# A change to a kernel

A Trainium2 kernel in raw Bass. Each change is traced through the code before it is run; then its result is given, and at the end why.

## The inputs

From the reference program:

~~~python
D_MODEL = 1024
BATCH = 1
SEQ = 256
DEPTH = 4
CTX_LEN = 256
GRID_W = 64
N_MIXERS = 3
EPS = 1e-6
NA_HEADS = 16
NA_HEAD_DIM = D_MODEL // NA_HEADS
NA_KH = 8
NA_KW = 16
NA_SCALE = NA_HEAD_DIM ** -0.5
RET_HEADS = 4
RET_QK_DIM = D_MODEL // RET_HEADS
RET_V_DIM = 2 * D_MODEL // RET_HEADS
RET_CHUNK = 128
ROPE_BASE = 10000.0
CONV_WIDTH = 31
FFN_HIDDEN = 2816
FFN_CONV_WIDTH = 3
N_NA_LAYERS = (DEPTH + 2) // 3
N_RET_LAYERS = (DEPTH + 1) // 3
N_CONV_LAYERS = DEPTH // 3
kernel_name = 'hybrid_na_retnet_conformer_dit'
F32 = jnp.float32
_drawn_inputs = setup_inputs
def setup_inputs(seed: int = 0) -> dict:
    key = jax.random.key(seed)
    ks = iter(jax.random.split(key, 48))
    D = D_MODEL
    def nrm(shape, scale):
        return jax.random.normal(next(ks), shape, F32) * scale
    base_logit = jnp.log(jnp.power(2.0, 5.0 + jnp.arange(RET_HEADS, dtype=F32)) - 1.0)
    return {
        'x': nrm((BATCH, SEQ, D), 1.0),
        'c': nrm((BATCH, D), 1.0),
        'ctx': nrm((BATCH, CTX_LEN, D), 1.0),
        'c_ctx': nrm((D,), 1.0),
        'ada_w': nrm((DEPTH, D, 6 * D), D ** -0.5),
        'ada_b': nrm((DEPTH, 6 * D), 0.02),
        'norm_mix': 1.0 + nrm((DEPTH, D), 0.1),
        'norm_ffn': 1.0 + nrm((DEPTH, D), 0.1),
        'na_w_qkv': nrm((N_NA_LAYERS, D, 3 * D), D ** -0.5),
        'na_w_o': nrm((N_NA_LAYERS, D, D), D ** -0.5),
        'na_q_gain': 1.0 + nrm((N_NA_LAYERS, NA_HEAD_DIM), 0.1),
        'na_k_gain': 1.0 + nrm((N_NA_LAYERS, NA_HEAD_DIM), 0.1),
        'na_rpb': nrm((N_NA_LAYERS, NA_HEADS, 2 * NA_KH - 1, 2 * NA_KW - 1), 0.1),
        'ret_w_q': nrm((N_RET_LAYERS, D, RET_HEADS * RET_QK_DIM), D ** -0.5),
        'ret_w_k': nrm((N_RET_LAYERS, D, RET_HEADS * RET_QK_DIM), D ** -0.5),
        'ret_w_v': nrm((N_RET_LAYERS, D, RET_HEADS * RET_V_DIM), D ** -0.5),
        'ret_w_g': nrm((N_RET_LAYERS, D, RET_HEADS * RET_V_DIM), D ** -0.5),
        'ret_w_o': nrm((N_RET_LAYERS, RET_HEADS * RET_V_DIM, D), (RET_HEADS * RET_V_DIM) ** -0.5),
        'ret_gn_gain': 1.0 + nrm((N_RET_LAYERS, RET_HEADS * RET_V_DIM), 0.1),
        'ret_decay_logit': base_logit + nrm((N_RET_LAYERS, 2, RET_HEADS), 0.1),
        'cv_w_pw1': nrm((N_CONV_LAYERS, D, 2 * D), D ** -0.5),
        'cv_b_pw1': nrm((N_CONV_LAYERS, 2 * D), 0.02),
        'cv_w_dw': nrm((N_CONV_LAYERS, CONV_WIDTH, D), CONV_WIDTH ** -0.5),
        'cv_b_dw': nrm((N_CONV_LAYERS, D), 0.02),
        'cv_ln_g': 1.0 + nrm((N_CONV_LAYERS, D), 0.1),
        'cv_ln_b': nrm((N_CONV_LAYERS, D), 0.02),
        'cv_w_pw2': nrm((N_CONV_LAYERS, D, D), D ** -0.5),
        'cv_b_pw2': nrm((N_CONV_LAYERS, D), 0.02),
        'ffn_w_up': nrm((DEPTH, D, 2 * FFN_HIDDEN), D ** -0.5),
        'ffn_w_dw': nrm((DEPTH, FFN_CONV_WIDTH, FFN_HIDDEN), FFN_CONV_WIDTH ** -0.5),
        'ffn_b_dw': nrm((DEPTH, FFN_HIDDEN), 0.02),
        'ffn_w_down': nrm((DEPTH, FFN_HIDDEN, D), FFN_HIDDEN ** -0.5),
    }
def setup_inputs(seed=0):
    import zlib
    import numpy as np
    out = dict(_drawn_inputs(seed))
    spreads = {}
    factors = {'na_q_gain': 4.091,
     'na_k_gain': 4.361,
     'na_rpb': 8.0,
     'cv_b_pw1': 8.0,
     'cv_b_dw': 8.0,
     'cv_ln_b': 8.0,
     'cv_b_pw2': 6.909,
     'ffn_b_dw': 3.375}
    for name, (base, spread) in spreads.items():
        noise = np.random.default_rng([zlib.crc32(name.encode()), seed]).standard_normal(out[name].shape)
        drawn = base * np.exp(spread * noise) if base else spread * noise
        out[name] = __import__('jax').numpy.asarray(drawn.astype(out[name].dtype))
    for name, factor in factors.items():
        out[name] = (out[name] * factor).astype(out[name].dtype)
    return out
~~~

## The kernel

This version passes the check below. Parts that the changes do not touch are left out, as marked.

~~~python
from contextlib import ExitStack
import numpy as np
import concourse.bass as bass
from concourse import mybir
F32 = mybir.dt.float32
F32R = mybir.dt.float32r
ALU = mybir.AluOpType
ACT = mybir.ActivationFunctionType
AX = mybir.AxisListType.X
P = 128
D = 1024
C = D // P
CTX = 256
SEQ = 256
T = CTX + SEQ
TB = T // P
DEPTH = 4
GRID_W = 64
EPS = 1e-6
ALL = slice(0, T)
CT = slice(0, CTX)
XT = slice(CTX, T)
NA_HEADS = 16
# ... lines 24 to 29 left out
RET_HEADS = 4
RET_QK = D // RET_HEADS
# ... lines 32 to 42 left out
GROUP = 8 * P
# ... lines 44 to 50 left out
class Step:
    def __init__(self, first, per=0, i=0):
        self.first, self.per, self.i = first, per, i
        self.slot = first % SLOTS
        self.n = first + per * i
        self.lap = first // SLOTS + (per // SLOTS) * i
    def ahead(self, k):
        return Step(self.first + k, self.per, self.i)
# ... lines 59 to 94 left out
        self.last = layer == DEPTH - 1
# ... lines 96 to 98 left out
        self.u0 = 8 * C if self.last else 0
        self.wide0 = 4 * C if self.last else 0
        per = 2 * len(self.blocks)
        self.ends = {n: (n // per, 0 if n % 8 == 3 and not self.last else 1) for n in range(3, self.n, 4)}
# ... lines 103 to 112 left out
def bodies(engine, count, unroll=False):
    if unroll:
        yield from range(count)
    else:
        with engine.Fori(0, count) as i:
            yield i
def peeled(engine, count):
    yield 0, True
    if count > 1:
        with engine.Fori(1, count) as i:
            yield i, False
def build(nc, x, ada, weights, ada_in, ada_bias, gain, na_gain, rpb, na_mask, rope, decay, dist, gn_gain,
# ... lines 125 to 127 left out
    with ctx:
        def sb(name, shape, dt=F32):
            return ctx.enter_context(nc.sbuf_tensor(name, shape, dt))
        def sem(name):
            return ctx.enter_context(nc.semaphore(name))
        X = sb("X", [P, C, T])
        Hhi = sb("Hhi", [P, C, T], F32R)
        Hlo = sb("Hlo", [P, C, T], F32R)
# ... lines 136 to 139 left out
        hb = sb("hb", [P, 2, T])
        total = sb("total", [P, T])
        square = sb("square", [P, 2, T])
        root = sb("root", [P, T])
# ... lines 144 to 146 left out
        rows = sb("rows", [P, 512])
        mod = sb("mod", [P, 2, 6 * C, 2])
        scale = sb("scale", [P, 2, C, 2])
        cfull = sb("cfull", [P, C, 2])
        csilu = sb("csilu", [P, C, QUAD])
        bias_ada = sb("bias_ada", [P, DEPTH, 6 * C])
        gains = sb("gains", [P, DEPTH, 2, C])
        qk_gain = sb("qk_gain", [P, 2, 2])
        mask = sb("mask", [P, GRID_W])
        cos_sin = sb("cos_sin", [P, 2, SEQ])
        logit = sb("logit", [P, 2 * RET_HEADS])
        small = sb("small", [P, 3, 2 * RET_HEADS])
        log_gamma = sb("log_gamma", [P, 2 * RET_HEADS])
        gn = sb("gn", [P, RET_VC])
        cvb = sb("cvb", [P, 6, C])
        cvf = sb("cvf", [P, C, CONV_W])
        fff = sb("fff", [P, DEPTH, FC, 4])
        one = sb("one", [P, P])
        one_head = sb("one_head", [P, P])
        ident = sb("ident", [P, P])
# ... lines 167 to 174 stand in the diff
        def region(*tensors):
            with ExitStack() as stack:
                return [stack.enter_context(nc.sbuf_tensor(n, s, dt)) for n, s, dt in tensors]
        RING = 2 * FC * T
        cv = hb
        ada_raw, = region(("ada_raw", [P, 16, GROUP], F32))
        Ghi, Glo = region(("Ghi", [P, FC, T], F32R), ("Glo", [P, FC, T], F32R))
        _, ada_ring = region(("ring_skip", [P, RING], F32), ("ada_ring", [P, 4, GROUP], F32))
        QK, V, rel, wide_pT = region(
            ("QK", [P, 2 * C, T], F32), ("V", [P, TB, D], F32), ("rel", [P, NA_HEADS, 6, GRID_W], F32),
            ("wide_pT", [P, 2, 2, TB, CTX], F32))
# ... lines 186 to 191 stand in the diff
        QKr, Vr, On, decay_t = region(
            ("QKr", [P, 2 * C, T], F32), ("Vr", [P, TB, 2 * D], F32), ("On", [P, TB, 2 * D], F32),
            ("decay_t", [P, 2, DIST_W], F32))
# ... lines 195 to 201 stand in the diff
            ("U", [P, 2, 2, CTX + 2 * CONV_PAD], F32), ("Uhi", [P, 2, 2, CTX + 2 * CONV_PAD], F32R),
            ("Ulo", [P, 2, 2, CTX + 2 * CONV_PAD], F32R), ("odd", [P, 2, T], F32), ("Wc", [P, C, T], F32),
            ("glu_s", [P, 2, T], F32), ("Dhi", [P, 2, PE_TAPS, P], F32R), ("Dlo", [P, 2, PE_TAPS, P], F32R),
            ("w_hi", [P, C, PE_TAPS], F32R), ("w_lo", [P, C, PE_TAPS], F32R), ("one_d", [P, P], F32))
        bank = [ctx.enter_context(nc.psum_tensor(f"bank{b}", [P, 512], F32)) for b in range(8)]
        first_ada = [sem(f"first_ada{s}") for s in range(16)]
        ada_loaded = [sem(f"ada_loaded{s}") for s in range(4)]
# ... lines 209 to 216 left out
        tile_free = sem("tile_free")
# ... lines 218 to 246 left out
        exped = sem("exped")
        p_turned = sem("p_turned")
# ... lines 249 to 251 left out
        inverted = sem("inverted")
        p_scaled = sem("p_scaled")
# ... lines 254 to 256 left out
        mask_made = sem("mask_made")
        ret_scored = sem("ret_scored")
        weighted = sem("weighted")
        ret_out = sem("ret_out")
# ... lines 261 to 294 left out
        FREE0 = 4
# ... lines 296 to 325 left out
        block = ctx.enter_context(nc.Block())
        @block.sync
        def _(sp):
# ... lines 329 to 376 left out
            sp.wait_ge(tile_free, FREE0 + last["down_tile"] + C)
# ... lines 378 to 380 left out
        def _(pool):
            g = nc.gpsimd
            def clear_total(r, tok):
                if r:
                    pool.wait_ge(norm_summed, upto(r - 1, XT))
                g.memset(total[:, tok], 0.0).then_inc(sum_step, 1)
            def add_square(r, nth, c, tok):
                g.tensor_tensor(square[:, c % 2, tok], X[:, c, tok], X[:, c, tok], ALU.mult).then_inc(sum_step, 1)
                pool.wait_ge(sum_step, sum_first(r) + 2 + 2 * nth)
                g.tensor_tensor(total[:, tok], total[:, tok], square[:, c % 2, tok], ALU.add).then_inc(sum_step, 1)
            def after_residual(r, tile0, tok):
                clear_total(r, tok)
                whole = C - 1 - (HALVED[r] == 2)
                for c in range(whole):
                    pool.wait_ge(tile_free, FREE0 + tile0 + 1 + c)
                    add_square(r, c, c, tok)
                if whole == C - 2:
                    pool.wait_ge(ctx_added, ctx_first(r) + 1)
                    add_square(r, whole, whole, CT)
                    pool.wait_ge(tile_free, FREE0 + tile0 + 1 + whole)
                    add_square(r, whole + 1, whole, XT)
            def pairs_staged(layer):
# ... lines 403 to 406 left out
                some = NA_HEADS // 2
                for half in range(2):
                    if half:
                        pool.wait_ge(rel_ready, 2 * j + 1)
                    for par in range(2):
                        for a in range(6):
                            at = (j * NA_HEADS + some * half) * RPB_H * RPB_W + (a + 5 - par) * RPB_W - 48
                            src = bass.AP(rpb.tensor, at, [[1, GRID_W], [RPB_H * RPB_W, some], [1, GRID_W]])
                            dst = rel_in[:, :, :].rearrange("p (h a) k -> p h a k", a=6)
                            g.dma_start(dst[64 * par:64 * par + 64, :, a, :], src).then_inc(rel_loaded, 16)
# ... lines 417 to 419 left out
                    g.tensor_tensor(rel[:, some * half:some * (half + 1), :, :].rearrange("p h a k -> p (h a) k"),
                                    rel_in[:, :, ::-1],
                                    mask[:, None, :].to_broadcast([P, some * 6, GRID_W]), ALU.add)\
                        .then_inc(rel_ready, 1)
                pool.wait_ge(rel_ready, 2 * j + 2)
# ... lines 425 to 433 stand in the diff
            clear_total(0, ALL)
            for c in range(C - 1):
                add_square(0, c, c, ALL)
            for layer, p in enumerate(layers):
                r = 2 * layer
                if layer % 3 == 0:
                    pairs_staged(layer)
                    out_tile = p["mix_tile"] + 24
                elif layer % 3 == 1:
                    def add(dst, a0, b0):
                        return g.tensor_tensor(dst, decay_t[:, 0, a0:a0 + CTX], decay_t[:, 1, b0:b0 + CTX], ALU.add)
                    for h in range(RET_HEADS):
                        if h:
                            pool.wait_ge(mask_made, 6 * h)
                        else:
                            pool.wait_ge(rope_step, 17)
                        g.dma_start(decay_t[:, :, :], dist).then_inc(dist_loaded, 16)
# ... lines 451 to 460 stand in the diff
                    for t in (U, Uhi, Ulo):
                        g.memset(t[:, :, :, 0:CONV_PAD].bitcast(F32), 0.0).then_inc(pads_cleared, 1)
                        g.memset(t[:, :, :, CTX + CONV_PAD:].bitcast(F32), 0.0).then_inc(pads_cleared, 1)
                    out_tile = p["mix_tile"] + 16
                after_residual(r + 1, out_tile, norm_tokens(layer, 1))
                if layer < DEPTH - 1:
                    after_residual(r + 2, p["down_tile"], ALL)
        @block.tensor
        def _(pe):
            t = nc.tensor
            def three(dst, st, w, hi, lo, start, stop):
                t.matmul(dst, Whi[:, st.slot, w], hi, start=start, stop=False)
                t.matmul(dst, Whi[:, st.slot, w], lo, start=False, stop=False)
                return t.matmul(dst, Wlo[:, st.slot, w], hi, start=False, stop=stop)
            def three_moving(dst, st, w, hi, lo, start, stop):
                t.matmul(dst, hi, Whi[:, st.slot, w], start=start, stop=False)
                t.matmul(dst, lo, Whi[:, st.slot, w], start=False, stop=False)
                return t.matmul(dst, hi, Wlo[:, st.slot, w], start=False, stop=stop)
            def tile(index, static, groups, hi, lo, tok, ready=None):
                pe.wait_ge(tile_free, index + 1)
                dst, k, count = bank[static % 4], 0, sum(n for _, n in groups)
                for st, n in groups:
                    pe.wait_ge(lo_split, st.n + 1)
                    for q in range(n):
                        if ready:
                            pe.wait_ge(ready[0], ready[1] + k + 1)
                        last = three(dst[:, tok], st, slice(P * q, P * q + P), hi[:, k, tok], lo[:, k, tok],
                                     k == 0, k == count - 1)
                        k += 1
                    last.then_inc(weights_used, 1)
            def two_tiles(index, steps, tok, ready):
                pe.wait_ge(tile_free, index + 2)
# ... lines 493 to 500 left out
            def three_tiles(index, steps, ready, r):
# ... lines 502 to 506 left out
                pe.wait_ge(tile_free, index + 2)
# ... lines 508 to 517 left out
                pe.wait_ge(tile_free, index + 3)
# ... lines 519 to 528 left out
            def last_halves(index, tiles, groups, hi, lo, r):
                for m in tiles:
                    pe.wait_ge(tile_free, index + m + 1)
# ... lines 532 to 567 left out
            def norm_sum(r, tok):
                pe.wait_ge(sum_step, sum_first(r + 1) - (2 if tok == CT and HALVED[r] == 2 else 0))
# ... lines 570 to 582 left out
            def tokens_major(first, count, tile0):
                for i, peeled_off in peeled(pe, count // 2):
                    for y in range(2):
                        for b in range(TB):
                            if not peeled_off:
                                pe.wait_ge(tile_free, tile0 + b + 1 + TB * (y - 1) + 2 * TB * i)
                            elif V_BANKS[y][b] < 4:
                                pe.wait_ge(tile_free, tile0 + V_BANKS[y][b] + 1)
# ... lines 591 to 600 left out
            def na(layer, p):
# ... lines 602 to 613 left out
                            three_tiles(p["mix_tile"], steps[:3], p["mix_ready"], 2 * layer)
# ... lines 615 to 617 left out
                                tile(p["mix_tile"] + k, m, [(steps[m], C)], Hhi, Hlo, tok)
# ... lines 619 to 627 left out
                tokens_major(p["v"], 2, p["mix_tile"] + 16)
                h = Heads(layer)
                def scores(n):
                    i, par, b = h.units[n]
                    keys = CT if b < 2 else ALL
                    half = slice(64 * par, 64 * par + 64)
                    if n >= 4:
                        pe.wait_ge(exped, h.u0 + n - 3)
                    t.matmul(bank[n % 4][:, keys], QK[half, i, P * b:P * b + P], QK[half, 8 + i, keys],
# ... lines 637 to 639 left out
                        pe.wait_ge(narrow_copied, h.narrow(n))
                    else:
                        pe.wait_ge(wide_copied, h.wide(n))
                def turn(n):
                    i, par, b = h.units[n]
                    pe.wait_ge(p_scaled, h.u0 + n + 1)
# ... lines 646 to 653 stand in the diff
                    copies(n - 1)
                    copies(n)
                    if h.group(n) >= 2:
                        pe.wait_ge(h_ready, p["o_ready"] + h.group(n) - 1)
                    turned = wide_pT[:, h.parity(i), :, :, :] if stream else narrow_pT
                    n_keys = TB if stream else 2
                    for kb in range(n_keys):
                        for par in range(2):
                            last = t.matmul(bank[h.out_bank(i, stream)][64 * par:64 * par + 64, 0:CTX],
                                            V[:, kb, NA_HD * (2 * i + par):NA_HD * (2 * i + par + 1)],
                                            turned[:, par, kb, :], start=kb == 0, stop=kb == n_keys - 1)
                    last.then_inc(attended, 1)
                for s in range(h.n // 2 + 3):
                    if s == 0:
                        pe.wait_ge(tile_free, FREE0 + p["mix_tile"] + 2 * C + TB)
                    if s == 1:
                        pe.wait_ge(tile_free, FREE0 + p["mix_tile"] + 2 * C + 2 * TB)
# ... lines 671 to 676 left out
                    if 2 * s - 5 in h.ends:
                        attend(2 * s - 5)
                tok = XT if last_layer else ALL
                pe.wait_ge(h_ready, p["o_ready"] + (C if last_layer else 2 * C))
                groups = [[(Step(p["o"] + m), C)] for m in range(C)]
                for m in range(C if last_layer else C - 2):
                    tile(p["mix_tile"] + 24 + m, m, groups[m], Hhi, Hlo, tok)
# ... lines 684 to 687 left out
                if not last_layer:
                    pe.wait_ge(mod_ready, 10)
                    last_halves(p["mix_tile"] + 28, (2, 3), groups[4:], Hhi, Hlo, 1)
            def retention(p):
                for i, first in peeled(pe, 4):
                    if first:
                        three_tiles(p["mix_tile"], [Step(p["mix"] + m) for m in range(3)], p["mix_ready"], 2)
# ... lines 695 to 719 stand in the diff
                            last.then_inc(ret_out, 1)
                scores(0)
# ... lines 722 to 730 stand in the diff
                        pe.wait_ge(ot_copied, c - 3)
                    for b in range(TB):
# ... lines 733 to 739 stand in the diff
                for m in range(C - 1):
                    tile(p["mix_tile"] + 48 + m, m, groups[m], Yhi, Ylo, ALL)
                last_halves(p["mix_tile"] + 52, (3,), groups[4:], Yhi, Ylo, 3)
            def conv(p):
                def gated(c):
                    steps = [Step(p["mix"] + 2 * c + m) for m in range(2)]
                    if c == 0:
                        three_tiles(p["mix_tile"], steps + [steps[1].ahead(1)], p["mix_ready"], 4)
                    else:
                        for m in range(1 if c == 1 else 0, 2):
                            tile(p["mix_tile"] + 2 * c + m, 2 * c + m, [(steps[m], C)], Hhi, Hlo, ALL)
                def taps_of(c):
# ... lines 752 to 756 left out
                    for n, tap in enumerate(pe_taps):
                        window = slice(tap, tap + CTX)
                        hi, lo = Uhi[:, k, :, window], Ulo[:, k, :, window]
                        dst = bank[6 + k][:, :].rearrange("p (s n) -> p s n", s=2)
# ... lines 761 to 788 left out
                        two_tiles(p["mix_tile"] + 16, [Step(p["o"] + m) for m in range(2)], ALL, p["o_ready"])
                    for m in range(2 if first else 0, 4 if first else 2):
                        tile(p["mix_tile"] + 16 + m + 4 * i, m, groups[m if first else 4 + m], Hhi, Hlo, ALL)
                last_halves(p["mix_tile"] + 20, (2, 3), groups[4:], Hhi, Hlo, 5)
# ... lines 793 to 850 left out
        def _(act):
# ... lines 852 to 855 left out
            def split(st):
                st = st.ahead(LEAD)
                if not isinstance(st.n, int) or st.n < n_groups:
                    split_group(st)
            def square_last(r, tok):
# ... lines 861 to 864 left out
                else:
                    act.wait_ge(tile_free, FREE0 + residual_end(r))
# ... lines 867 to 901 left out
            def na(layer, p):
# ... lines 903 to 921 left out
                for i in bodies(act, 2):
                    for quarter in range(4):
                        split(Step(p["v"] + quarter, 4, i))
                h = Heads(layer)
                a.preload_act_table(ACT.Exp)
                def copy_turned(n):
                    i, par, b = h.units[n]
                    act.wait_ge(p_turned, h.u0 + n + 1)
                    before = n // 4 - (4 if last_layer else 2)
                    if before >= 0:
                        act.wait_ge(attended, h.u0 // 4 + before + 1)
                    a.activation(wide_pT[:, h.parity(i), par, :, P * (b - 2):P * (b - 1)],
                                 bank[4 + n % 2][:, :].rearrange("p (k q) -> p k q", q=P), ACT.Copy)\
                        .then_inc(wide_copied, 1)
                def exponentials(n):
                    i, par, b = h.units[n]
                    keys = CT if b < 2 else ALL
                    act.wait_ge(peaked, h.u0 + n + 1)
# ... lines 940 to 957 stand in the diff
                a.preload_act_table(ACT.Sqrt)
                for m in range(C if last_layer else C - 2):
                    split(Step(p["o"] + m))
            def retention(p):
                act.wait_ge(lg_step, 2)
# ... lines 963 to 965 left out
                for i in bodies(act, 4):
                    for m in range(4):
                        split(Step(p["mix"] + m, 4, i))
                for i in bodies(act, 4):
                    for m in range(4):
                        split(Step(p["v"] + m, 4, i))
                act.wait_ge(lg_step, 6)
                def decays(h):
                    act.wait_ge(dist_loaded, 16 * (h + 1))
                    for way in range(2):
                        lg = log_gamma[:, RET_HEADS * way + h:RET_HEADS * way + h + 1]
                        a.activation(decay_t[:, way, :], decay_t[:, way, :], ACT.Exp, scale=lg).then_inc(decayed, 1)
                decays(0)
                for h in range(RET_HEADS):
                    if h + 1 < RET_HEADS:
                        decays(h + 1)
# ... lines 982 to 997 stand in the diff
                for m in range(2 * C - 2):
                    split(Step(p["o"] + m))
            def conv(p):
                def diagonals(c):
                    if c >= 2:
                        act.wait_ge(conv_done, c - 1)
                    for n in range(PE_TAPS):
                        a.activation(Dhi[:, c % 2, n, :], ident[:, :], ACT.Identity,
                                     scale=w_hi[:, c, n:n + 1].bitcast(F32))
                        last = a.activation(Dlo[:, c % 2, n, :], ident[:, :], ACT.Identity,
# ... lines 1008 to 1013 left out
                for c in range(C):
# ... lines 1015 to 1021 left out
                    act.wait_ge(tile_free, FREE0 + p["mix_tile"] + 2 * c + 1)
# ... lines 1023 to 1033 left out
                for c in range(C):
# ... lines 1035 to 1037 left out
                    a.activation(square[:, c % 2, :], Wc[:, c, :], ACT.Square).then_inc(ln_square, 1)
# ... lines 1039 to 1042 left out
                for c in range(C):
# ... lines 1044 to 1047 left out
                    a.activation(Hhi[:, c, :], hb[:, c % 2, :], ACT.Copy).then_inc(h_hi, 1)
# ... lines 1049 to 1051 left out
            def ffn(layer, p):
# ... lines 1053 to 1055 left out
                for i in bodies(act, FC // 2):
                    for m in range(4):
                        split(Step(p["up"] + m, 4, i))
                        k = m // 2
                        act.wait_ge(tile_free, FREE0 + p["up_tile"] + m + 1 + 4 * i)
# ... lines 1061 to 1091 left out
        def _(dve):
# ... lines 1093 to 1097 left out
            def split(st):
                st = st.ahead(LEAD)
                if not isinstance(st.n, int) or st.n < n_groups:
                    split_group(st)
            def ada_rows(index):
                dve.wait_ge(ada_used, index - ADA_FIRST + 1)
                v.tensor_copy(rows[:, :], bank[6][:, :]).then_inc(rows_copied, 1)
# ... lines 1105 to 1122 left out
            def norm_scale(r):
                layer, part = r // 2, r % 2
                dve.wait_ge(mod_ready, (10 if part else 4) if layer == 0 else ADA_SLICES * (layer + 1))
                v.scalar_tensor_tensor(scale[:, part, :, :],
                                       mod[:, layer % 2, C * (3 * part + 1):C * (3 * part + 2), :],
                                       1.0, gains[:, layer, part, :].unsqueeze(2).to_broadcast([P, C, 2]),
                                       ALU.add, ALU.mult).then_inc(scale_ready, 1)
                dve.wait_ge(scale_ready, r + 1)
            def normed_chunks(r, half, first, end):
# ... lines 1132 to 1135 left out
                def low(c):
                    dve.wait_ge(h_hi, ready + c + 1)
                    v.scalar_tensor_tensor(Hlo[:, c, hs], ring[c % 4][:, hs],
                                           mod[:, layer % 2, 3 * C * part + c, half:half + 1],
                                           Hhi[:, c, hs].bitcast(F32), ALU.add, ALU.subtract).then_inc(h_ready, 1)
                if first == 0:
                    dve.wait_ge(norm_rstd, upto(r, XT if half or r == 0 else CT))
                for c in range(first, end):
                    if c >= 4:
                        dve.wait_ge(h_ready, ready + c - 3)
                    v.scalar_tensor_tensor(ring[c % 4][:, hs], X[:, c, hs], scale[:, part, c, half:half + 1],
                                           spread_bank(r, hs)[:, hs], ALU.mult, ALU.mult).then_inc(norm_scaled, 1)
# ... lines 1148 to 1179 left out
            def add_half(layer, part):
                def add(m, src, half, hs, done):
                    v.scalar_tensor_tensor(X[:, m, hs], src[:, hs], mod[:, layer % 2, C * (3 * part + 2) + m, half:half + 1],
                                           X[:, m, hs], ALU.mult, ALU.add).then_inc(done, 1)
                return add
            def residual(layer, part, src, m, tok):
# ... lines 1186 to 1188 left out
                last.then_inc(tile_free, 1)
# ... lines 1190 to 1208 left out
            def tokens_major(first, count, dst):
                for i in bodies(dve, count // 2):
                    for y in range(2):
# ... lines 1212 to 1214 left out
                        for b in range(TB):
                            v.tensor_copy(dst[:, b, bass.ts(2 * i + y, 512)], bank[V_BANKS[y][b]][:, :])\
                                .then_inc(tile_free, 1)
            def na(layer, p):
# ... lines 1219 to 1221 left out
                for nth, tok in ((0, ALL), (1, XT if last_layer else ALL)):
                    part = 1 - nth
                    def normed(m, k, i, tok):
                        dve.wait_ge(qk_root, qk0 + k + 1)
                        v.reciprocal(na_root[:, m, tok], na_root[:, m, tok]).then_inc(qk_rstd, 1)
                        dve.wait_ge(qk_rstd, qk0 + k + 1)
                        v.scalar_tensor_tensor(QK[:, C * part + m + 4 * i, tok], bank[m][:, tok],
                                               qk_gain[:, j, part:part + 1],
                                               na_root[:, m, tok], ALU.mult, ALU.mult).then_inc(tile_free, 1)
# ... lines 1231 to 1244 left out
                def peaks(n):
                    i, par, b = h.units[n]
                    keys = CT if b < 2 else ALL
                    dve.wait_ge(scored, h.u0 + n + 1)
                    if b >= 2:
                        a0 = 2 if b == 2 else 0
                        sx = bank[n % 4][:, XT].rearrange("p (r k) -> p r k", k=GRID_W)
                        v.tensor_tensor(sx, sx, rel[:, 2 * i + par, a0:a0 + 4, :], ALU.add).then_inc(biased, 1)
# ... lines 1253 to 1261 stand in the diff
                    if n >= 8:
                        dve.wait_ge(attended, n // 4 - 1)
                    v.tensor_copy(narrow_pT[:, par, :, P * b:P * b + P],
                                  bank[4 + n % 2][:, CT].rearrange("p (k q) -> p k q", q=P)).then_inc(narrow_copied, 1)
                def out_low(n):
                    i, stream = h.ends[n]
                    hs = XT if stream else CT
                    dve.wait_ge(h_hi, p["o_ready"] + n // 4 + 1)
                    v.tensor_tensor(Hlo[:, i, hs], bank[h.out_bank(i, stream)][:, 0:CTX], Hhi[:, i, hs].bitcast(F32),
                                    ALU.subtract).then_inc(h_ready, 1)
# ... lines 1272 to 1282 stand in the diff
                    if 2 * s - 7 in h.ends:
                        out_low(2 * s - 7)
                tok = XT if last_layer else ALL
                projected(layer, 0, p["o"], 1, tok, {} if layer else ADA_IN_O, 0)
            def retention(p):
                cos, sin = cos_sin[:, 0, :], cos_sin[:, 1, :]
                v.tensor_scalar(small[:, 1, :], logit[:, :], -1.0, None, ALU.mult).then_inc(lg_step, 1)
# ... lines 1290 to 1296 left out
                for i in bodies(dve, 4):
                    for k in range(2):
                        split(Step(p["mix"] + 2 * k, 4, i))
# ... lines 1300 to 1304 left out
                        v.tensor_tensor(rope_t[:, 0, :], first[:, XT], cos, ALU.mult)
                        v.tensor_tensor(rope_t[:, 1, :], first[:, XT], sin, ALU.mult)
                        v.tensor_copy(QKr[:, j, CT], first[:, CT]).then_inc(tile_free, 1)
                        v.tensor_tensor(rope_t[:, 2, :], second[:, XT], sin, ALU.mult)
                        v.tensor_tensor(rope_t[:, 3, :], second[:, XT], cos, ALU.mult)
                        v.tensor_copy(QKr[:, j + 1, CT], second[:, CT]).then_inc(tile_free, 1)
                        dve.wait_ge(tile_free, FREE0 + p["mix_tile"] + 2 * k + 2 + 4 * i)
                        v.tensor_tensor(QKr[:, j, XT], rope_t[:, 0, :], rope_t[:, 2, :], ALU.subtract)\
                            .then_inc(rope_step, 1)
                        v.tensor_tensor(QKr[:, j + 1, XT], rope_t[:, 1, :], rope_t[:, 3, :], ALU.add)\
                            .then_inc(rope_step, 1)
# ... lines 1316 to 1325 stand in the diff
                    if h + 1 < RET_HEADS:
                        weighted_scores(h + 1)
                    dve.wait_ge(ret_out, 3 * h + 3)
                    for b in range(TB):
                        v.bn_stats(stats[:, b, :], bank[4 + b][:, :]).then_inc(gn_stat, 1)
                    dve.wait_ge(gn_stat, 2 * TB * h + TB)
                    for b in range(TB):
                        v.bn_aggr(mv[:, b, :], stats[:, b, :]).then_inc(gn_stat, 1)
                    dve.wait_ge(gn_root, h + 1)
                    v.reciprocal(sd4[:, :], sd4[:, :]).then_inc(gn_rstd, 1)
                    dve.wait_ge(gn_rstd, h + 1)
# ... lines 1337 to 1349 stand in the diff
                projected(1, 0, p["o"], 2, ALL, {}, 0)
            def conv(p):
                w4 = Wc[:, :, :].rearrange("p c (s n) -> p c s n", s=2)
                z4 = odd[:, :, :].rearrange("p k (s n) -> p k s n", s=2)
                inside = slice(CONV_PAD, CONV_PAD + CTX)
                def add_pe_taps(c):
                    dve.wait_ge(conv_done, c + 1)
                    dve.wait_ge(tap_done, (len(taps) + 1) * (c + 1))
                    v.scalar_tensor_tensor(Wc[:, c, :], bank[6 + c % 2][:, :], cvb[:, 2, c:c + 1], odd[:, c % 2, :],
                                           ALU.add, ALU.add).then_inc(taps_summed, 1)
                v.tensor_scalar(one_d[:, :], one[:, :], 1.0 / D, None, ALU.mult)
# ... lines 1361 to 1364 left out
                for c in range(C):
# ... lines 1366 to 1369 left out
                    v.scalar_tensor_tensor(U[:, k, :, inside], bank[2 * k][:, :].rearrange("p (s n) -> p s n", s=2),
                                           cvb[:, 0, c:c + 1], pair, ALU.add, ALU.mult).then_inc(tile_free, 1)
                    if c == 0:
                        split(steps[0])
                    dve.wait_ge(tile_free, FREE0 + p["mix_tile"] + 2 * c + 1)
                    dve.sem_inc(tile_free, 1)
                    done = (len(taps) + 1) * c
                    for n, tap in enumerate(taps):
                        w = cvf[:, c, tap:tap + 1]
                        acc = w4[:, c, :, :] if n % 2 == 0 else z4[:, k, :, :]
                        if n < 2:
                            v.tensor_scalar(acc, U[:, k, :, tap:tap + CTX], w, None, ALU.mult).then_inc(tap_done, 1)
                        else:
# ... lines 1383 to 1385 left out
                            v.scalar_tensor_tensor(acc[:, :, lo:hi], U[:, k, :, lo + tap:hi + tap], w, acc[:, :, lo:hi],
                                                   ALU.mult, ALU.add).then_inc(tap_done, 1)
# ... lines 1388 to 1396 left out
                    v.tensor_tensor(odd[:, k, :], odd[:, k, :], Wc[:, c, :], ALU.add).then_inc(tap_done, 1)
# ... lines 1398 to 1402 left out
                v.reciprocal(token_root[:, :], token_root[:, :]).then_inc(ln_rstd, 1)
# ... lines 1404 to 1413 left out
                for c in range(C):
                    if c >= 2:
                        dve.wait_ge(h_ready, p["o_ready"] + c - 1)
                    v.tensor_tensor(hb[:, c % 2, :], Wc[:, c, :], bank[4][:, :], ALU.mult).then_inc(ln_scaled, 1)
# ... lines 1418 to 1420 left out
                def biased_out(c, src, tok):
                    dve.wait_ge(tile_free, FREE0 + p["mix_tile"] + 16 + c - 1)
# ... lines 1423 to 1431 left out
                def add(c, src, half, hs, done):
                    if half == 0:
                        dve.wait_ge(tile_free, FREE0 + p["mix_tile"] + 16 + c - 1)
                    v.tensor_scalar(glu_s[:, c % 2, hs], src[:, hs], cvb[:, 5, c:c + 1], None, ALU.add)\
                        .then_inc(cv_y, 1)
                    dve.wait_ge(cv_y, c + 2 * half + 1)
                    add_half(2, 0)(c, glu_s[:, c % 2, :], half, hs, done)
                norm_halves(5, (C - 2, C - 1), add, [Step(p["o"] + C - 2 + n) for n in range(2)])
            def ffn(layer, p):
# ... lines 1441 to 1443 left out
                for i in bodies(dve, FC // 2):
                    for m in range(4):
# ... lines 1446 to 1452 left out
                        if m % 2 == 0:
# ... lines 1454 to 1457 left out
                            v.tensor_scalar(c3, u3, f[:, 0, 1:2], f[:, 0, 3:4], ALU.mult, ALU.add).then_inc(ffn_tap, 1)
                            dve.wait_ge(ffn_tap, 2 * FC * layer + 2 * k + 1 + 4 * i)
                            v.scalar_tensor_tensor(c3[:, :, 1:], u3[:, :, :-1], f[:, 0, 0:1], c3[:, :, 1:],
                                                   ALU.mult, ALU.add).then_inc(ffn_tap, 1)
                            dve.wait_ge(ffn_tap, 2 * FC * layer + 2 * k + 2 + 4 * i)
                            v.scalar_tensor_tensor(c3[:, :, :-1], u3[:, :, 1:], f[:, 0, 2:3], c3[:, :, :-1],
                                                   ALU.mult, ALU.add).then_inc(tile_free, 1)
                            split(st)
                        else:
                            dve.wait_ge(gelu_done, FC * layer + k + 1 + 2 * i)
                            v.tensor_tensor(cv[:, k, tok], cv[:, k, tok], bank[m][:, tok], ALU.mult)\
                                .then_inc(tile_free, 1)
# ... lines 1470 to 1476 left out
            dve.sem_inc(tile_free, FREE0)
# ... lines 1478 to 1480 left out
            for s in range(4):
                dve.wait_ge(ada_rows_made, s + 1)
                v.tensor_copy(rows[:, :], bank[5 + s % 2][:, :]).then_inc(rows_copied, 1)
# ... lines 1484 to 1588 left out
~~~

## The check

Each version is built for the chip and then run in the instruction-level simulator with its race detector on. The run must end, and the outputs must be finite and agree with the reference within bounds. A version can fail by a data race, a semaphore race, a deadlock, NaN or inf, wrong values, a read of memory that it has not written, or a refusal by the build. The simulator fills memory that was never written with NaN and refuses most reads of bytes that still belong to an earlier tile.

## Change 1, to the kernel above

~~~diff
--- before.py
+++ after.py
@@ -167,8 +167,8 @@
         picker = sb("picker", [P, 2])
         eps = sb("eps", [P, 1])
         peak = sb("peak", [P, 4])
-        psum_p = sb("psum_p", [P, 4])
-        rinv = sb("rinv", [P, 4])
+        psum_p = sb("psum_p", [P, 4, 2])
+        rinv = sb("rinv", [P, 4, 2])
         stats = sb("stats", [P, TB, 6])
         mv = sb("mv", [P, TB, 2])
         sd4 = sb("sd4", [P, TB])
@@ -186,6 +186,9 @@
         _, narrow_pT = region(
             ("narrow_skip", [P, 2 * C * T + TB * D + NA_HEADS * 6 * GRID_W + 2 * TB * CTX], F32),
             ("narrow_pT", [P, 2, 2, CTX], F32))
+        _, inverse = region(
+            ("inverse_skip", [P, 2 * C * T + TB * D + NA_HEADS * 6 * GRID_W + 4 * TB * CTX], F32),
+            ("inverse", [P, 4, P], F32))
         _, rel_in = region(("na_qk", [P, 2 * C * T], F32), ("rel_in", [P, NA_HEADS // 2 * 6, GRID_W], F32))
         _, na_sq, na_root = region(("na_skip", [P, 2 * C * T + TB * D + NA_HEADS * 6 * GRID_W], F32),
                                    ("na_sq", [P, 2, T], F32), ("na_root", [P, 4, T], F32))
@@ -195,7 +198,7 @@
         OT, = region(("OT", [P, RET_VC, T], F32))
         Yhi, Ylo = region(("Yhi", [P, RET_VC, T], F32R), ("Ylo", [P, RET_VC, T], F32R))
         _, rope_t = region(("ret_skip", [P, 2 * C * T + 2 * TB * 2 * D], F32), ("rope_t", [P, 4, SEQ], F32))
-        A = [hb[:, 0, :], square[:, 0, :], square[:, 1, :]]
+        A = [[hb[:, 0, :], square[:, 0, :], square[:, 1, :]], [hb[:, 1, :], root[:, :], total[:, :]]]
         ring = [hb[:, 0, :], hb[:, 1, :], square[:, 0, :], square[:, 1, :]]
         prob = ring
         U, Uhi, Ulo, odd, Wc, glu_s, Dhi, Dlo, w_hi, w_lo, one_d = region(
@@ -425,9 +428,16 @@
                 h = Heads(layer)
                 for n, (i, par, b) in enumerate(h.units):
                     keys = CT if b < 2 else ALL
-                    pool.wait_ge(inverted, h.u0 + n + 1)
-                    g.tensor_scalar(prob[n % 4][:, keys], prob[n % 4][:, keys], rinv[:, n % 4:n % 4 + 1], None,
-                                    ALU.mult).then_inc(p_scaled, 1)
+                    pool.wait_ge(inverted, h.u0 // 2 + n // 2 + 1)
+                    over_sum = rinv[:, n // 2 % 4, par:par + 1]
+                    if b < 2:
+                        g.tensor_scalar(prob[n % 4][:, keys], prob[n % 4][:, keys], over_sum, None, ALU.mult)\
+                            .then_inc(p_scaled, 1)
+                    else:
+                        if n >= 4:
+                            pool.wait_ge(p_turned, h.u0 + n - 3)
+                        g.tensor_scalar(inverse[:, n % 4, :], ident[:, :], over_sum, None, ALU.mult)\
+                            .then_inc(p_scaled, 1)
             g.memset(csilu[:, :, :], 0.0).then_inc(c_ready, 1)
             g.memset(eps[:, :], EPS).then_inc(c_ready, 1)
             pool.wait_ge(x_loaded, 16)
@@ -451,10 +461,11 @@
                         pool.wait_ge(decayed, 2 * h + 2)
                         for b, (left, right) in enumerate((((P, 3 * P), (3 * P, P)), ((0, 2 * P), (2 * P, 0)),
                                                            ((P, 3 * P), (0, 2 * P)))):
-                            if h:
-                                pool.wait_ge(ret_out, 3 * (h - 1) + b + 1)
-                            add(A[b][:, CT], *left).then_inc(mask_made, 1)
-                            add(A[b][:, XT], *right).then_inc(mask_made, 1)
+                            if h >= 2:
+                                pool.wait_ge(ret_out, 3 * (h - 2) + b + 1)
+                            add(A[h % 2][b][:, CT], *left).then_inc(mask_made, 1)
+                            add(A[h % 2][b][:, XT], *right).then_inc(mask_made, 1)
+                    pool.wait_ge(ret_out, 3 * RET_HEADS)
                     out_tile = p["mix_tile"] + 48
                 else:
                     pool.wait_ge(norm_summed, upto(r, XT))
@@ -646,8 +657,11 @@
                     if n >= 2:
                         copies(n - 2)
                     for kb in range(2 if b < 2 else TB):
-                        last = t.transpose(bank[4 + n % 2][:, P * kb:P * kb + P], prob[n % 4][:, P * kb:P * kb + P],
-                                           ident[:, :])
+                        dst, block = bank[4 + n % 2][:, P * kb:P * kb + P], prob[n % 4][:, P * kb:P * kb + P]
+                        if b < 2:
+                            last = t.transpose(dst, block, ident[:, :])
+                        else:
+                            last = t.matmul(dst, block, inverse[:, n % 4, :], start=True, stop=True)
                     last.then_inc(p_turned, 1)
                 def attend(n):
                     i, stream = h.ends[n]
@@ -695,25 +709,29 @@
                     for m in range(3 if first else 0, 4):
                         tile(p["mix_tile"] + m + 4 * i, m, [(Step(p["mix"] + m, 4, i), C)], Hhi, Hlo, ALL)
                 tokens_major(p["v"], 4, p["mix_tile"] + 16)
-                pe.wait_ge(tile_free, FREE0 + p["mix_tile"] + 32)
                 pe.wait_ge(rope_step, 17)
                 def scores(h):
-                    if h:
-                        pe.wait_ge(weighted, 3 * h)
                     for kb in range(TB):
+                        if h and kb < 3:
+                            pe.wait_ge(weighted, 3 * (h - 1) + kb + 1)
+                        elif h == 0 and kb in (0, 2):
+                            pe.wait_ge(tile_free, FREE0 + p["mix_tile"] + (28 if kb == 0 else 29))
                         dst = bank[kb][:, :] if kb < 2 else bank[2][:, CTX * (kb - 2):CTX * (kb - 1)]
                         for d in range(2):
                             last = t.matmul(dst, QKr[:, C + 2 * h + d, P * kb:P * kb + P],
                                             QKr[:, 2 * h + d, ALL if kb < 2 else XT], start=d == 0, stop=d == 1)
-                    last.then_inc(ret_scored, 1)
+                        if kb != 2:
+                            last.then_inc(ret_scored, 1)
                 def mix_values(h):
                     for kb in range(TB):
                         pe.wait_ge(weighted, 3 * h + min(kb, 2) + 1)
                         for b in range(0 if kb < 2 else 2, TB):
                             if h and kb == 0:
                                 pe.wait_ge(gn_done, TB * (h - 1) + b + 1)
-                            a = A[kb][:, P * b:P * b + P] if kb < 2 else \
-                                A[2][:, CTX * (kb - 2) + P * (b - 2):CTX * (kb - 2) + P * (b - 1)]
+                            if h == 0 and kb == 0 and b == 0:
+                                pe.wait_ge(tile_free, FREE0 + p["mix_tile"] + 32)
+                            a = A[h % 2][kb][:, P * b:P * b + P] if kb < 2 else \
+                                A[h % 2][2][:, CTX * (kb - 2) + P * (b - 2):CTX * (kb - 2) + P * (b - 1)]
                             last = t.matmul(bank[4 + b][:, :], a, Vr[:, kb, RET_V * h:RET_V * (h + 1)],
                                             start=kb == 0, stop=kb == (1 if b < 2 else 3))
                         if kb != 2:
@@ -722,9 +740,12 @@
                 for h in range(RET_HEADS):
                     if h + 1 < RET_HEADS:
                         scores(h + 1)
+                    else:
+                        pe.wait_ge(weighted, 3 * RET_HEADS)
+                        for m in range(2):
+                            tile(p["mix_tile"] + 32 + m, m, [(Step(p["g"] + m), C)], Hhi, Hlo, ALL)
                     mix_values(h)
-                for m in range(2):
-                    tile(p["mix_tile"] + 32 + m, m, [(Step(p["g"] + m), C)], Hhi, Hlo, ALL)
+                tile(p["mix_tile"] + 34, 2, [(Step(p["g"] + 2), C)], Hhi, Hlo, ALL)
                 pe.wait_ge(gn_done, TB * RET_HEADS)
                 for c in range(RET_VC):
                     if c >= 4:
@@ -733,7 +754,7 @@
                         last = t.transpose(bank[4 + c % 4][:, P * b:P * b + P], On[:, b, P * c:P * c + P], ident[:, :])
                     last.then_inc(gn_turned, 1)
                 for i, first in peeled(pe, 4):
-                    for m in range(2 if first else 0, 4):
+                    for m in range(3 if first else 0, 4):
                         tile(p["mix_tile"] + 32 + m + 4 * i, m, [(Step(p["g"] + m, 4, i), C)], Hhi, Hlo, ALL)
                 pe.wait_ge(tile_free, FREE0 + p["mix_tile"] + 48)
                 groups = [[(Step(p["o"] + 2 * m), 8), (Step(p["o"] + 2 * m + 1), 8)] for m in range(C)]
@@ -940,18 +961,18 @@
                     if n >= 4:
                         act.wait_ge(p_turned, h.u0 + n - 3)
                     a.activation(prob[n % 4][:, keys], bank[n % 4][:, keys], ACT.Exp, bias=peak[:, n % 4:n % 4 + 1],
-                                 accum_out=psum_p[:, n % 4:n % 4 + 1]).then_inc(exped, 1)
+                                 accum_out=psum_p[:, n // 2 % 4, par:par + 1]).then_inc(exped, 1)
                 def out_high(n):
                     i, stream = h.ends[n]
                     act.wait_ge(attended, h.u0 // 4 + n // 4 + 1)
                     a.activation(Hhi[:, i, XT if stream else CT], bank[h.out_bank(i, stream)][:, 0:CTX], ACT.Copy)\
                         .then_inc(h_hi, 1)
                 for s in range(h.n // 2 + 4):
-                    if 2 * s - 7 in h.ends:
-                        out_high(2 * s - 7)
                     for n in (2 * s, 2 * s + 1):
                         if n < h.n:
                             exponentials(n)
+                    if 2 * s - 7 in h.ends:
+                        out_high(2 * s - 7)
                     for n in (2 * s - 4, 2 * s - 3):
                         if 0 <= n < h.n and h.units[n][2] >= 2:
                             copy_turned(n)
@@ -982,16 +1003,19 @@
                     a.preload_act_table(ACT.Sqrt)
                     act.wait_ge(gn_stat, 2 * TB * (h + 1))
                     a.activation(sd4[:, :], mv[:, :, 1], ACT.Sqrt, bias=eps[:, :]).then_inc(gn_root, 1)
+                    if h == 2:
+                        split(Step(p["g"]))
                 for c in range(RET_VC):
                     act.wait_ge(gn_turned, c + 1)
                     a.activation(OT[:, c, :], bank[4 + c % 4][:, :], ACT.Copy).then_inc(ot_copied, 1)
                 a.preload_act_table(ACT.Silu)
-                for i in bodies(act, 4):
+                for i, first in peeled(act, 4):
                     for m in range(4):
                         st = Step(p["g"] + m, 4, i)
                         act.wait_ge(weights_used, st.n + 1)
                         a.activation(ring[m], bank[m][:, :], ACT.Silu).then_inc(gate_silu, 1)
-                        split(st)
+                        if not (first and m == 0):
+                            split(st)
                         act.wait_ge(y_made, m + 1 + 4 * i)
                         a.activation(Yhi[:, m + 4 * i, :], ring[m], ACT.Copy).then_inc(y_hi, 1)
                 a.preload_act_table(ACT.Sqrt)
@@ -1253,9 +1277,11 @@
                         dve.wait_ge(biased, h.wide(n))
                     v.tensor_reduce(peak[:, n % 4:n % 4 + 1], bank[n % 4][:, keys], axis=AX, op=ALU.max,
                                     negate=True).then_inc(peaked, 1)
-                def invert_sum(n):
-                    dve.wait_ge(exped, h.u0 + n + 1)
-                    v.reciprocal(rinv[:, n % 4:n % 4 + 1], psum_p[:, n % 4:n % 4 + 1]).then_inc(inverted, 1)
+                def invert_sums(s):
+                    dve.wait_ge(exped, h.u0 + 2 * s + 2)
+                    if s >= 4:
+                        dve.wait_ge(p_scaled, h.u0 + 2 * s - 6)
+                    v.reciprocal(rinv[:, s % 4, :], psum_p[:, s % 4, :]).then_inc(inverted, 1)
                 def copy_turned(n):
                     i, par, b = h.units[n]
                     dve.wait_ge(p_turned, h.u0 + n + 1)
@@ -1272,11 +1298,10 @@
                 for s in range(h.n // 2 + 4):
                     if 2 * s < h.n:
                         peaks(2 * s)
-                    for n in (2 * s - 2, 2 * s - 1):
-                        if 0 <= n < h.n:
-                            invert_sum(n)
                     if 2 * s < h.n:
                         peaks(2 * s + 1)
+                    if 0 < s <= h.n // 2:
+                        invert_sums(s - 1)
                     for n in (2 * s - 4, 2 * s - 3):
                         if 0 <= n < h.n and h.units[n][2] < 2:
                             copy_turned(n)
@@ -1316,10 +1341,10 @@
                         split(st)
                 tokens_major(p["v"], 4, Vr)
                 def weighted_scores(h):
-                    dve.wait_ge(ret_scored, h + 1)
                     for b in range(3):
+                        dve.wait_ge(ret_scored, 3 * h + b + 1)
                         dve.wait_ge(mask_made, 6 * h + 2 * b + 2)
-                        v.scalar_tensor_tensor(A[b], bank[b][:, :], RET_QK ** -0.5, A[b],
+                        v.scalar_tensor_tensor(A[h % 2][b], bank[b][:, :], RET_QK ** -0.5, A[h % 2][b],
                                                ALU.mult, ALU.mult).then_inc(weighted, 1)
                 weighted_scores(0)
                 for h in range(RET_HEADS):
@@ -1337,13 +1362,16 @@
                     for b in range(TB):
                         v.tensor_scalar(On[:, b, RET_V * h:RET_V * (h + 1)], bank[4 + b][:, :], mv[:, b, 0:1],
                                         sd4[:, b:b + 1], ALU.subtract, ALU.mult).then_inc(gn_done, 1)
-                for i in bodies(dve, 4):
+                    if h == 2:
+                        split(Step(p["g"]))
+                for i, first in peeled(dve, 4):
                     for m in range(4):
                         dve.wait_ge(gate_silu, m + 1 + 4 * i)
                         v.scalar_tensor_tensor(ring[m], OT[:, m + 4 * i, :], gn[:, bass.ds(m + 4 * i, 1)],
                                                ring[m], ALU.mult, ALU.mult).then_inc(y_made, 1)
                         dve.wait_ge(y_made, m + 1 + 4 * i)
-                        split(Step(p["g"] + m, 4, i))
+                        if not (first and m == 0):
+                            split(Step(p["g"] + m, 4, i))
                         dve.wait_ge(y_hi, m + 1 + 4 * i)
                         v.tensor_tensor(Ylo[:, m + 4 * i, :], ring[m], Yhi[:, m + 4 * i, :].bitcast(F32),
                                         ALU.subtract).then_inc(tile_free, 1)
~~~

### Trace

1. Hunks in order.
- `psum_p`, `rinv`: [P,4] becomes [P,4,2].
- New region `inverse` [P,4,P], placed after a skip.
- `A` becomes two sets: hb0, square0, square1 and hb1, root, total.
- Pool attention: waits `inverted` per pair; wide units write `inverse` instead of scaling `prob`.
- Pool masks: `ret_out` wait two heads back, plus a final wait.
- PE turn: wide blocks use a matmul against `inverse`.
- PE retention: split bank waits, three `ret_scored` per head, gate tiles 0 and 1 before the last `mix_values`, tile 2 after it.
- ACT: accumulator index, `out_high` after the exponentials, one early split, peeled gate loop.
- DVE: `invert_sums` per pair after both peaks, per-bank score waits, early split, peeled gate loop.

2. Small tiles. Growth is 32 bytes per partition, so no sum is needed. The skip of `inverse` is 2·8·512 = 8192, plus 4·1024 = 4096, plus 16·6·64 = 6144, plus 4·4·256 = 4096, giving 22528 words. `wide_pT` has 2·2·4·256 = 4096 words and ends exactly there, so NA tiles do not overlap `inverse`, which spans words 22528 to 23039.

3. Which other region covers these words? `RING = 2 * FC * T`; with FFN_HIDDEN 2816, FC = 22, so RING = 22528. `ada_ring` [P,4,GROUP] starts at word 22528 and slot 0 covers 22528 to 23551. `inverse` therefore lies wholly in `ada_ring[:, 0, 0:512]`. Before the change no NA tile reached the ring.

4. Is that ring live in an NA layer? `projected(layer, 0, p["o"], 1, tok, {} if layer else ADA_IN_O, 0)` puts modulation slices into the output projection of layer 0. The prologue makes four slices, matching `ada_raw` (16 groups, four per slice). Residuals need gate chunks 2C onward, from slice 4 on, and PE waits `mod_ready, 10` before the last halves. So slices 8 and 9 are consumed right after attention. Four groups of 1024 words hold one slice, so the ring's first fill includes slot 0. The data of slice 8 must be in place early in the projection.

5. What orders that fill with `inverse`? Pool writes `inverse[:, n % 4, :]` after `inverted` and `p_turned`; PE reads it in `turn`. A safe fill would need a wait on SP that follows the last wide `p_turned`. The diff has no hunk in `@block.sync`. SP's lines 329 to 376 are left out, so the exact wait is not visible. Weight loads for `o` are gated by slots released in the v phase and can run ahead through attention; a ring fill beside them has no printed edge to Pool. The Trainium skill's DMA page gives only the completion semaphore as ordering, so DMA and Pool writes would be unordered. This stays open on the hidden wait, with strong suspicion.

6. Later use in layer 3: `inverse` is rewritten when modulation for all layers is already used by PE. Pool's first write follows `inverted`, from `exped`, from `scored` on PE, after those reads. Closed.

7. Matmul turn: out = prob.T @ diag(1/sum), giving out[k,q] = prob[q,k]/sum[q]. The output is 128 fp32 columns in a single bank, with `start=True`. Values and operands are right. Pool touches only SBUF.

8. Pair indexing. Does unit 2s, 2s+1 hold par 0 and 1? The `units` lines are omitted. Groups of four end a context or stream set, and the pair layout cannot be settled further. `rinv` reuse: s=4 waits `p_scaled` u0+2, units 0 and 1. A middle s=8 waits 10, units 8 and 9. `psum_p` slot 0 is rewritten at n=8 after `p_turned` 5, meaning unit 4 turned, hence pair 2 inverted, after pair 0. Closed. In the last layer u0=64, and `h.u0 // 2` = 32 matches 32 reciprocals from layer 0.

9. `inverse` reuse: n waits `p_turned` u0+n-3, which is unit n-4. Closed within the kernel's own ring.

10. Deadlock from the DVE order? `peaks(2s+1)` waits for score 2s+1; PE needs `exped` for unit 2s-3, whose slot needs unit 2s-7 turned, needing pair s-4, inverted at iteration s-3. If PE placed a turn between the two scores, a cycle could arise; those six lines are hidden. On ACT, exponentials before `out_high(2s-7)` need unit 2s-3 turned, whose copy dependency is unit 2s-5, made at iteration s-1 by ACT if wide and by DVE if narrow. `attend(2s-7)` needs only outputs two groups back. No printed cycle.

11. Retention masks: h=0 and h=1 use separate sets. h=2 waits `ret_out` 1, 2, 3; h=3 waits 4, 5, 6. PE increments at kb 0, 1, 3. Total is A[1][2], and `pool.wait_ge(ret_out, 3 * RET_HEADS)` closes `clear_total` against its last read. `root` and hb1 come after the norm chain through `rope_step` 17.

12. Scores: h=1 waits `weighted` 1, 2, 3; kb=3 shares bank 2 and follows kb=2. `ret_scored` reaches 3, 6, 9, 12, and DVE waits 3h+b+1. For h=0 the thresholds 28 and 29 depend on the hidden `V_BANKS`; the NA waits at TB and 2·TB fit banks 0 and 1 freeing in the first quartet. `mix_values(0)` waits for 32 before reading Vr.

13. Gate tiles: tile 34 waits `tile_free` 35 over mix_tile while FREE0+32 = 36 is available. `weighted` 12 protects banks 0 to 2. ACT and DVE both call `split(Step(p["g"]))` at h=2 and skip it once in the peeled trip, so counts match. DVE's `weighted_scores(3)` is issued before its h=2 `ret_out` wait, so PE's wait for 12 ends.

14. Ranking: the one new access with no visible cover is Pool writing and PE reading `inverse` in the bytes of `ada_ring` slot 0 during layer 0, just before those slices are consumed. If the hidden SP fill precedes the end of attention, the race detector meets two unordered writers first; wrong modulation would only follow. Hidden pair order and hidden `V_BANKS` rank lower. The forecast is a data race, held back by the unseen SP wait.

Verdict before the run: it fails with a data race (chance of passing: 42 in 100).

### Result

The version read memory that it had not written, or went out of bounds.

~~~text
RuntimeError: Attempt to read data for sbuf tensor ada_ring (id: 49) accessed memory that's potentially conflicting with
  - inverse (line 177, 
~~~

## Trying a fix

Steps 3 and 14 found the bytes: `inverse` lies inside `ada_ring`, and the message, cut after `inverse`'s line 177, names that pair on a read of `ada_ring`. The repair needs 512 words outside the ring; `root` has them and is likely idle during attention.

~~~diff
--- before.py
+++ after.py
@@ -187,7 +187,5 @@
             ("narrow_skip", [P, 2 * C * T + TB * D + NA_HEADS * 6 * GRID_W + 2 * TB * CTX], F32),
             ("narrow_pT", [P, 2, 2, CTX], F32))
-        _, inverse = region(
-            ("inverse_skip", [P, 2 * C * T + TB * D + NA_HEADS * 6 * GRID_W + 4 * TB * CTX], F32),
-            ("inverse", [P, 4, P], F32))
+        inverse = root[:, :].rearrange("p (n q) -> p n q", q=P)
         _, rel_in = region(("na_qk", [P, 2 * C * T], F32), ("rel_in", [P, NA_HEADS // 2 * 6, GRID_W], F32))
         _, na_sq, na_root = region(("na_skip", [P, 2 * C * T + TB * D + NA_HEADS * 6 * GRID_W], F32),
~~~

`root` holds exactly 4·P words and lies outside the region, so no ring fill meets it. The norm before attention should be done with `root` before the first score, and the next norm follows the last turn on the tensor engine. The new risk is a hidden use of `root` during attention; the pair order of `units` and the left-out turn order could also still hide a second fault. Chance of passing: 77 in 100.

The patched version passed the check.

The run bears out the overlap: with `inverse` in `root`, 512 words outside the ring, the check passes. This cures the fault, adds no wait, and gives up no part of the change. That `root` is idle during attention was a guess at left-out lines; the pass supports it, though the patched version was not run on a chip. The other hunks passed together, none tested alone.

## Why change 1 failed

The deciding rule is the check's own: most reads of bytes that still belong to another tensor are refused, whether or not a wait orders the two writers. Before the change Pool scaled `prob` in place, so attention wrote nothing past `wide_pT` and the ring's words stayed its own. A chip would likely be harmed too (not run): the overwritten words would be modulation weights, and no printed line restores them.

The trace in hindsight. Steps 3 and 4 reached the place, and the trace rightly forecast a failure, but of the wrong kind. Step 5 asked only which edge orders the DMA fill with Pool's write, and step 14 concluded "the race detector meets two unordered writers first". That assumed the pair would be unordered, as did step 5's "so DMA and Pool writes would be unordered"; the message shows whose bytes the read found.

The case where the fill is ordered before the write was never followed. There, prefetched data is destroyed without any race, and the next read of `ada_ring` finds bytes that belong to `inverse`. Step 14 considered only "wrong modulation" as a consequence, although the check "refuses most reads of bytes that still belong to an earlier tile".

The printed code made a fill during attention plausible, though it does not show how that fill is ordered: the ring starts exactly where `wide_pT` ends, so before the change no attention tile stood in the way of such a fill. With so certain an overlap, a 42 percent chance of passing was too generous. The patched version keeps the attention order and the retention changes that steps 8 to 13 examined, and the check found no second fault in them. Step 10's "needs only outputs two groups back" is too narrow, since `attend` also calls `copies(n - 1)` and `copies(n)`; the patched run ended all the same.

To carry over. When a change adds a region behind a hand-computed skip, compare its word range with every other region's and ask who reads the overlapped bytes next. If a prefetched buffer lies there, follow both orders: unordered writes, and an ordered overwrite followed by a read under the old name.
